# A change to a kernel

A Trainium2 kernel in raw Bass. Each change is traced through the code before it is run; then its result is given, and at the end why.

## The inputs

From the reference program:

~~~python
D_MODEL = 1024
BATCH = 1
SEQ = 256
DEPTH = 2
CHUNK = 64
N_MIXERS = 2
N_LAYERS_A = (DEPTH + 1) // 2
N_LAYERS_B = DEPTH // 2
SGU_BLOCK = 128
SGU_WIDTH = 2 * D_MODEL
SGU_GROUPS = 16
SGU_GROUP_DIM = SGU_WIDTH // SGU_GROUPS
RWKV_HEAD_DIM = 64
RWKV_HEADS = D_MODEL // RWKV_HEAD_DIM
DECAY_LORA = 64
AAA_LORA = 64
MV_LORA = 32
GATE_LORA = 128
FFN_HIDDEN = 4 * D_MODEL
RMS_EPS = 1e-6
LN_EPS = 1e-5
GN_EPS = 64e-5
DEPTH_2 = 1
ATTN_HEADS = 8
HEAD_DIM = 64
ATTN_WIDTH = ATTN_HEADS * HEAD_DIM
Q_BLOCK = 128
POOL_WINDOWS = (2, 4, 8, 16)
POOL_GROUPS = len(POOL_WINDOWS)
POOL_WIDTH = D_MODEL - ATTN_WIDTH
POOL_GROUP_DIM = POOL_WIDTH // POOL_GROUPS
IN_WIDTH = 3 * ATTN_WIDTH + ATTN_HEADS + POOL_WIDTH
N_EXPERT_GROUPS = 4
EXPERTS_PER_GROUP = 8
TOP_K_EXPERT = 2
D_EXPERT = 256
N_MOD = 6
EPS = 1e-6
NEG_INF = -1e30
FGATE_BIAS_INIT = 3.0
_drawn_inputs = setup_inputs
def setup_inputs(seed=0):
    out = dict(first_inputs(seed))
    for name, value in second_inputs(seed + 1).items():
        if name != "x":
            out[name + "_2"] = value
    return out
def setup_inputs(seed=0):
    import zlib
    import numpy as np
    out = dict(_drawn_inputs(seed))
    spreads = {}
    factors = {'sgu_b_in': 4.034,
     'sgu_ln_g': 3.485,
     'sgu_ln_b': 6.029,
     'rwkv_w_lora_a': 8.0,
     'rwkv_w_lora_b': 8.0,
     'rwkv_a0': 3.892,
     'rwkv_k_k': 4.035,
     'rwkv_k_a': 3.482,
     'rwkv_ln_g': 4.721,
     'rwkv_ln_b': 7.67,
     'norm_mix_g_2': 8.0,
     'norm_ffn_g_2': 4.723,
     'norm_final_g_2': 8.534,
     'b_fgate_2': 37.508,
     'pool_scale_2': 2.828,
     'b_router_group_2': 8.0,
     'b_router_expert_2': 8.0}
    for name, (base, spread) in spreads.items():
        noise = np.random.default_rng([zlib.crc32(name.encode()), seed]).standard_normal(out[name].shape)
        drawn = base * np.exp(spread * noise) if base else spread * noise
        out[name] = __import__('jax').numpy.asarray(drawn.astype(out[name].dtype))
    for name, factor in factors.items():
        out[name] = (out[name] * factor).astype(out[name].dtype)
    return out
~~~

## The kernel

This version passes the check below. Parts that the changes do not touch are left out, as marked.

~~~python
from contextlib import ExitStack
import numpy as np
import concourse.bass as bass
from concourse import mybir
F32 = mybir.dt.float32
F32R = mybir.dt.float32r
ALU = mybir.AluOpType
ACT = mybir.ActivationFunctionType
AX = mybir.AxisListType
P = 128
SEQ, D = 256, 1024
TT = SEQ // P
# ... lines 13 to 17 left out
CH = 64
NCH = SEQ // CH
# ... lines 20 to 63 left out
def shape_constants():
# ... lines 65 to 69 left out
    t = np.arange(P)[:, None] % CH
    s = np.arange(CH)[None, :]
# ... lines 72 to 81 left out
    put("not_chunk_start", np.broadcast_to((np.arange(SEQ) % CH != 0) * 1.0, (P, SEQ)))
# ... lines 83 to 87 left out
    one = (np.arange(HEADS)[:, None] == np.arange(D)[None, :] // HD).astype(np.float32)
    return np.concatenate([one, np.zeros_like(one), one])
def pool_matrices():
    out = np.zeros((PG, SEQ, SEQ), np.float32)
    for g, w in enumerate(WINDOWS):
# ... lines 93 to 103 left out
    rows = np.zeros((P, 2 + AH // 2))
# ... lines 105 to 120 left out
def build(nc, a, out):
    with ExitStack() as ctx:
        sems = {}
        def sem(name):
            if name not in sems:
                sems[name] = ctx.enter_context(nc.semaphore(name))
            return sems[name]
# ... lines 128 to 155 left out
        def tiles(ap, k=KT):
# ... lines 157 to 288 left out
        r_level, r_X = [None, *spare[:4], r_M], spare[5]
        r_Q = spare[4].rearrange("p t h s -> p (t h s)")[:, 0:1024].rearrange("p (i h s) -> p i h s", i=4, h=8)
# ... lines 291 to 309 left out
        ps = ctx.enter_context(nc.psum_tensor("ps", [P, 8, 512], F32))
# ... lines 311 to 472 left out
        def _(pool):
# ... lines 474 to 493 left out
            pool.tensor_copy(r_Y.rearrange("p t h (s two) -> p (t h) s two", two=2)[:, :, :, 0],
                             cc("ident64").rearrange("p (s two) -> p s two", two=2)[:, :, 0].unsqueeze(1
                             ).to_broadcast([P, TT * HEADS, CH // 2])).then_inc(sem("level_masked"), 1)
            def of_level(lv):
                for t in range(TT):
                    if lv == 1:
                        pool.wait_ge(sem("mat_done"), 4 * t + 1)
                    mask = cc("level_lower", CH * (lv - 1), CH).unsqueeze(1).to_broadcast([P, HEADS // 2, CH])
                    for part in range(2):
                        hs = slice(HEADS // 2 * part, HEADS // 2 * (part + 1))
                        ins = pool.tensor_tensor(r_level[lv][:, t, hs, :], r_M[:, t, hs, :], mask, ALU.mult)
# ... lines 505 to 509 left out
            for name in ("Arb", "Aak", "Ark"):
# ... lines 511 to 514 left out
                for part in range(4):
                    some = all_heads[:, HEADS // 2 * part:HEADS // 2 * (part + 1), :]
                    ins = pool.tensor_tensor(some, some, cc(mask).unsqueeze(1).to_broadcast([P, HEADS // 2, CH]), ALU.mult)
# ... lines 518 to 524 left out
        def _(act):
            def hi(n, i=0, per=0):
# ... lines 527 to 536 left out
                act.activation(whi[n % RING][:, :], raw[n % RING][:, :], ACT.Copy).then_inc(hi_done, 1)
# ... lines 538 to 564 left out
            def gains(m, dst, gain, shift=None, js=range(KT)):
                for j in js:
# ... lines 567 to 569 left out
                    if shift is None:
                        ins = act.activation(dst[:, j, :], src, ACT.Copy, scale=gain(j))
# ... lines 572 to 578 left out
            def hi_part(n, k):
# ... lines 580 to 582 left out
                act.activation(whi[n][:, at], raw[n][:, at], ACT.Copy).then_inc(hi_done if k == 3 else sem("hi_part"), 1)
# ... lines 584 to 615 left out
            def gate_hi(q):
# ... lines 617 to 619 left out
                act.activation(Ah[:, 512 * (q % 2):512 * (q % 2) + 512], ps[:, 4 + q % 4, :], ACT.Copy
# ... lines 621 to 627 left out
            def ffn(layer, n):
# ... lines 629 to 655 left out
                if layer == 1:
# ... lines 657 to 660 left out
                    for odd in range(2):
                        act.activation(wf_part(0, odd), w_f, ACT.Copy).then_inc(sem("c_sigmoid"), 1)
# ... lines 663 to 666 left out
                act.activation(one_less[:, 0:24], mu[:, 24:48], ACT.Copy, scale=-1.0, bias=1.0).then_inc(sem("lora_mid"), 1)
                act.activation(one_less[:, 24:32], col[:, COL["k_a"]:COL["k_a"] + 8], ACT.Copy, scale=-1.0, bias=1.0
                               ).then_inc(sem("lora_mid"), 1)
                for i in range(ROUNDS):
# ... lines 671 to 674 left out
                    for at, w, p in ((0, 64, 3), (64, 64, 4), (128, 128, 5)):
                        now, past = r_la[:, i, at:at + w], r_la_past[:, i, at:at + w]
                        act.activation(past, now, ACT.Copy, scale=mu[:, 8 * p + i:8 * p + i + 1])
                        ins = act.activation(now, now, ACT.Copy, scale=one_less[:, 8 * p + i - 24:8 * p + i - 23])
                    ins.then_inc(sem("lora_weights"), 1)
            def rwkv():
# ... lines 681 to 683 left out
                def high(p):
                    for q in range(4):
                        act.wait_ge(sem("xs"), 4 * p + q + 1)
                        if p and q < 3:
                            act.wait_ge(sem("mixed_free"), 3 * (p - 1) + q + 1)
                        elif p:
                            act.wait_ge(used, MIX + 4 * p)
                        act.activation(Hh[:, 512 * q:512 * (q + 1)], slot(4)[:, 512 * q:512 * (q + 1)], ACT.Copy
                                       ).then_inc(sem("xs_hi"), 1)
                high(0)
                act.wait_ge(sem("lora_mm"), 1)
                act.activation(r_mid[0:64, :], ps[0:64, 2, 0:SEQ], ACT.Tanh).then_inc(sem("lora_mid"), 1)
                act.activation(r_mid[64:128, :], ps[64:128, 2, 0:SEQ], ACT.Copy).then_inc(sem("lora_mid"), 1)
                act.wait_ge(sem("lora_mm"), 2)
                act.activation(gsig, ps[:, 3, 0:SEQ], ACT.Sigmoid).then_inc(sem("g_sigmoid"), 1)
                for m, (dst, bias) in enumerate(((r_sg, "w0"), (r_a, "a0"))):
                    for q in range(4):
                        act.wait_ge(sem("lora2_mm"), q + 1)
                        for j in (2 * q, 2 * q + 1):
                            ins = act.activation(dst[:, j, :], ps[:, 4 * (1 - m) + q, 256 * (j % 2):256 * (j % 2 + 1)],
                                                 ACT.Sigmoid, bias=colv(bias, j))
                        ins.then_inc(sem("lora_sigmoid"), 1)
                act.dma_start(r_headrows, a["head_rows"]).then_inc(sem("headrows_in"), 16)
                def k_copies(c):
                    act.wait_ge(used, MIX + c + 1)
                    src = ps[:, 4 + c, :].rearrange("p (f n) -> p f n", f=2)
                    act.activation(r_k[:, 2 * c:2 * c + 2, :], src, ACT.Copy)
                    for f in range(2):
                        j = 2 * c + f
                        act.activation(r_kk[:, j, :], src[:, f, :], ACT.Copy, scale=colv("k_k", j))
                        ins = act.activation(r_squares[:, j, :], src[:, f, :], ACT.Square, scale=colv("k_k", j))
                    ins.then_inc(sem("rwkv_copied"), 1)
                    hi(MIX + c + 4)
                def r_copies(c):
                    act.wait_ge(used, MIX + 4 + c + 1)
                    act.activation(r_r[:, 2 * c:2 * c + 2, :], ps[:, 4 + c, :].rearrange("p (f n) -> p f n", f=2),
                                   ACT.Copy).then_inc(sem("rwkv_copied"), 1)
                    hi(MIX + 4 + c + 4)
                for c in range(3):
                    k_copies(c)
                high(1)
                k_copies(3)
                act.wait_ge(sem("cum_excl"), 1)
                act.activation(slot(5), slot(5), ACT.Exp, scale=-KAPPA).then_inc(sem("decay"), 1)
                act.wait_ge(sem("kk_sum_mm"), 1)
                act.activation(r_norm, ps[0:3 * HEADS, 3, 0:SEQ], ACT.Sqrt).then_inc(sem("root"), 1)
                for c in range(3):
                    r_copies(c)
                high(2)
                r_copies(3)
                act.wait_ge(sem("rinv_mm"), 4)
                act.dma_start(r_gb, a["rwkv_g_lora_b"][0]).then_inc(sem("headrows_in"), 16)
                act.wait_ge(sem("xs"), 12)
                act.activation(slot(1), slot(6), ACT.Exp, scale=KAPPA).then_inc(sem("decay"), 1)
                act.wait_ge(sem("k_products"), 1)
                for j in range(KT):
                    ins = act.activation(r_a[:, j, :], r_a[:, j, :], ACT.Identity, scale=colv("k_a", j),
                                         bias=one_less[:, 24 + j:25 + j])
                ins.then_inc(sem("decay"), 1)
                act.wait_ge(sem("decay"), 2)
                act.activation(slot(6), slot(6), ACT.Exp, scale=-KAPPA).then_inc(sem("decay"), 1)
                for half in range(2):
                    act.wait_ge(used, MIX + 8 + 2 * half + 2)
                    for t in range(TT):
                        act.activation(r_v[:, t, 512 * half:512 * (half + 1)], ps[:, 4 + 2 * half + t, :], ACT.Copy
                                       ).then_inc(sem("rwkv_copied"), 1)
                for step, (name, t, first) in enumerate(MATRIX_STEPS[:5]):
                    if name == "M":
                        continue
                    act.wait_ge(sem("mat_mm"), step + 1)
                    for q in range(4):
                        if name == "B" and q % 2 == 0:
                            act.wait_ge(sem("mat_done"), 4 * t + q // 2 + 2)
                        src = ps[:, first + q, :].rearrange("p (h w s) -> p h w s", h=4, w=2)
                        if name == "B":
                            ins = act.activation(r_Arb[:, t, quarter(q), :], src[:, :, 1, :], ACT.Copy)
                        else:
                            ins = act.activation(r_Aark[:, t, quarter(q), :, :], src, ACT.Copy)
                        ins.then_inc(sem("mat_copied"), 1)
                def turned(n):
                    act.wait_ge(sem("turned_mm"), n + 1)
                    return ps[:, 6 + n % 2, :]
                def by_heads(q):
# ... lines 767 to 774 stand in the diff
                def turned_kt(q):
                    act.activation(r_ktm[:, q // 2, by_heads(q), :], turned(4 + q).rearrange("p (h s) -> p h s", h=8),
                                   ACT.Copy).then_inc(sem("turned"), 1)
                def turned_at(q):
                    act.activation(r_AU[:, q // 2, by_heads(q), 0, :], turned(8 + q).rearrange("p (h s) -> p h s", h=8),
                                   ACT.Copy).then_inc(sem("turned"), 1)
                def gate(q):
                    act.activation(r_gT[:, 2 * q:2 * q + 2, :], turned(12 + q).rearrange("p (f n) -> p f n", f=2), ACT.Copy
                                   ).then_inc(sem("turned"), 1)
                def bonus_part(q):
                    src = turned(16 + q).rearrange("p (f n) -> p f n", f=2)
                    for f in range(2):
                        ins = act.activation(r_B[:, 2 * q + f, :], src[:, f, :], ACT.Identity, bias=colv("ln_b", 2 * q + f))
                    ins.then_inc(sem("turned"), 1)
                def turned_U(q):
                    act.activation(r_AU[:, q // 2, by_heads(q), 1, :], turned(20 + q).rearrange("p (h s) -> p h s", h=8),
                                   ACT.Copy).then_inc(sem("turned"), 1)
                for q in range(4):
                    turned_bt(q)
                for lv, other in ((1, turned_kt), (2, turned_at), (3, gate), (4, bonus_part), (5, turned_U)):
                    product_q(lv, 0)
                    product_q(lv, 1)
                    other(0)
                    product_q(lv, 2)
                    other(1)
                    product_q(lv, 3)
                    other(2)
                    other(3)
                for b in range(8):
                    t, q = b // 4, b % 4
                    act.wait_ge(sem("PS_mm"), b + 1)
                    act.activation(r_PS[:, t, 4 * q:4 * q + 4, :, :],
                                   ps[:, (b + 4) % 8, :].rearrange("p (h w s) -> p h w s", h=4, w=2), ACT.Copy
                                   ).then_inc(sem("PS"), 1)
                for c in range(2):
                    hi(FIRST["rwkv_o"] + c)
                for pair in ((0, 1), (2, 3)):
                    for b in pair:
                        act.wait_ge(sem("y_mm"), b + 1)
                        act.activation(r_sq[:, 512 * b:512 * (b + 1)], ps[:, (b + 2) % 4, :], ACT.Square
                                       ).then_inc(sem("y_sq"), 1)
                    for b in pair:
                        act.wait_ge(sem("gn_var"), b + 1)
                        act.activation(gst[:, 32 + 8 * b:40 + 8 * b], gst[:, 64 + 8 * b:72 + 8 * b], ACT.Sqrt, bias=gn_eps,
                                       scale=1.0 / HD).then_inc(sem("gn_std"), 1)
                for q in range(4):
                    act.wait_ge(sem("y_gated"), q + 1)
                    act.activation(ChT[:, 2 * q:2 * q + 2, :], ps[:, 4 + q, :].rearrange("p (f n) -> p f n", f=2), ACT.Copy
                                   ).then_inc(sem("y_hi"), 1)
                for c in range(2, 4 + AHEAD):
                    hi(FIRST["rwkv_o"] + c)
            ffn(0, FIRST["ffn0"])
            def gates_and_mixer():
                act.wait_ge(sem("ada_used"), 27)
                act.dma_start(gates[:, 0, :], a["b_ada_2"][:, 2 * D:3 * D].to_broadcast([P, D])
                              ).then_inc(sem("gate_in"), 16)
                act.dma_start(gates[:, 1, :], a["b_ada_2"][:, 5 * D:6 * D].to_broadcast([P, D])
                              ).then_inc(sem("gate_in"), 16)
                for t in range(TT):
                    act.wait_ge(x_part, 4 * 3 + 2 * t + 2)
                    act.activation(tiles(slot(4), 2)[:, 0, :], Xv[:, t, :], ACT.Square, scale=D ** -0.5,
                                   accum_out=ss_first[:, t:t + 1]).then_inc(sem("norm_ss"), 1)
                    act.wait_ge(sem("scaled_x"), t + 1)
                    act.activation(tiles(slot(4), 2)[:, 1, :], scaled_x[:, t, :], ACT.Square, scale=D ** -0.5,
                                   accum_out=ss[:, t:t + 1]).then_inc(sem("norm_ss"), 1)
                    act.wait_ge(sem("norm_ss"), first_sum(t) + 1)
                    act.wait_ge(sem("eps_first"), t + 1)
                    act.activation(std[:, t:t + 1], ss[:, t:t + 1], ACT.Sqrt, bias=eps_first[:, t:t + 1]
                                   ).then_inc(sem("norm_std"), 1)
                for t in range(TT):
                    act.activation(std_first[:, t:t + 1], ss_first[:, t:t + 1], ACT.Sqrt, bias=eps
                                   ).then_inc(sem("norm_std"), 1)
                act.wait_ge(sem("modcol"), 2)
                for j in range(KT):
                    if j % 2 == 0:
                        act.wait_ge(sem("norm_tp"), 4 * 4 + j // 2 + 1)
                    src = ps[:, 4 + j // 2, 256 * (j % 2):256 * (j % 2 + 1)]
                    ins = act.activation(HhT[:, j, :], src, ACT.Identity, scale=gain2[:, j:j + 1], bias=modcol[:, j:j + 1])
                    if j % 2 == 0:
                        act.activation(src, src, ACT.Identity, scale=gain2[:, j:j + 1], bias=modcol[:, j:j + 1])
# ... lines 855 to 860 left out
                for c in range(4):
                    act.wait_ge(used, IN + c + 1)
                    act.activation((qT if c < 2 else kT)[:, 2 * (c % 2):2 * (c % 2) + 2, :],
                                   ps[:, 4 + c, :].rearrange("p (f n) -> p f n", f=2), ACT.Copy,
# ... lines 865 to 881 left out
                def token_copies(dst, first):
                    for t in range(TT):
                        act.activation(dst[:, t, :], ps[:, first + t, :], ACT.Copy).then_inc(sem("in2_copied"), 1)
                def pool_high(g):
                    act.wait_ge(sem("pmix_mm"), g + 1)
                    act.activation(C2hT[:, 4 + g, :], ps[:, 6 + g % 2, SEQ:2 * SEQ], ACT.Copy, scale=colv("pool_scale", g)
# ... lines 888 to 905 left out
                for j in range(2):
                    act.wait_ge(sem("att_tp"), j + 1)
                    act.activation(C2h[:, 512 * j:512 * (j + 1)], ps[:, 6 + j, :], ACT.Copy).then_inc(sem("c2_hi"), 1)
# ... lines 909 to 967 left out
        def _(dve):
# ... lines 969 to 1041 left out
            dve.memset(tiles(wsT, SG)[CH:P, :, 0:CH], 0.0).then_inc(sem("ws_masked"), 1)
# ... lines 1043 to 1156 left out
            def rwkv():
# ... lines 1158 to 1234 left out
                do(dve.tensor_copy(wend.rearrange("p (j c) -> p j c", c=NCH), r_cum[:, :, CH - 1:SEQ:CH]))
# ... lines 1236 to 1248 left out
                def wide(ap):
                    return ap.unsqueeze(1).to_broadcast([P, 8, CH])
# ... lines 1251 to 1254 left out
                def all_heads(ap):
                    return ap.unsqueeze(1).unsqueeze(1).to_broadcast([P, 2, KT, CH])
# ... lines 1257 to 1260 left out
                for step in range(4):
# ... lines 1262 to 1267 left out
                    else:
                        y = by_parity(r_Y, t)[:, :, :, 1:CH:2]
                        for g in range(2):
                            src = ps[:, first + 2 * g:first + 2 * g + 2, :].rearrange("p q (j s) -> p (q j) s", s=2 * CH)
                            dve.tensor_tensor(y[:, g, :, :], src[:, :, 1:CH:2],
                                              all_heads(cc("pair_upper"))[:, g, :, 1:CH:2], ALU.mult
                                              ).then_inc(sem("mat_done"), 1)
                        dve.wait_ge(sem("mat_done"), 4 * t + 3)
                        dve.tensor_tensor(y, y, all_heads(cc("ident64"))[:, :, :, 1:CH:2], ALU.add
# ... lines 1277 to 1291 left out
                def packed(bank, lv):
                    return ps[:, bank, 0:8 * CH // 2].rearrange("p (h b s) -> p h b s", h=8, s=2 ** lv)
# ... lines 1294 to 1314 left out
                for lv in range(1, 6):
                    def y_part(i):
                        t, g = i // 2, i % 2
                        dve.wait_ge(sem("invY_mm"), 4 * (lv - 1) + i + 1)
                        for rows in ((slice(0, P),) if lv < 5 else (slice(0, CH // 2), slice(CH, 3 * CH // 2))):
# ... lines 1320 to 1328 left out
                def state(c, bank):
                    dve.wait_ge(sem("H_mm"), c + 1)
                    decay = wend.rearrange("p (j c) -> p j c", c=NCH)[:, :, c:c + 1].to_broadcast([P, KT, HD])
                    dve.tensor_tensor(r_Z[:, (c + 1) % 2, :, :], ps[:, bank, :].rearrange("p (j v) -> p j v", j=KT), decay,
                                      ALU.mult).then_inc(sem("Z"), 1)
                def carry(c, banks):
                    dve.wait_ge(sem("GR_mm"), c)
                    for half, bank in enumerate(banks):
                        js = slice(4 * half, 4 * half + 4)
                        rt = r_rt[:, js, CH * c:CH * (c + 1)]
                        src = ps[:, bank, :].rearrange("p (j w s) -> p j w s", j=4, w=2)
                        dve.tensor_tensor(rt, src[:, :, 0, :], rt, ALU.add)
                        ins = dve.tensor_tensor(r_GT[:, c, js, :], src[:, :, 1, :],
                                                cc("ident64").unsqueeze(1).to_broadcast([P, 4, CH]), ALU.add)
# ... lines 1343 to 1348 left out
                rt = r_rt[:, :, CH * 3:CH * 4]
# ... lines 1350 to 1524 left out
            def moe():
# ... lines 1526 to 1710 left out
                for n, b in enumerate((0, 2, 1, 3)):
# ... lines 1712 to 1738 left out
        def _(pe):
# ... lines 1740 to 1749 left out
            def feature_tiles(n, bank, xh, xl, wait_k=None):
                wh, wl = piece(whi, n, KT), piece(wlo, n, KT)
                for f in range(2):
                    for k in range(KT):
# ... lines 1754 to 1756 left out
                        ins = mm3(ps[:, bank, 256 * f:256 * (f + 1)], wh[:, k, c], wl[:, k, c],
                                  xh[:, k, :], xl[:, k, :], k == 0, k == KT - 1)
                return ins
            def first_tiles(n, bank, xh, xl, wait_k=None, free=None):
                wh, wl = piece(whi, n, KT), piece(wlo, n, KT)
                for k in range(KT):
                    if wait_k:
                        wait_k(k)
                    if k == 0:
                        pe.matmul(ps[:, bank, :], zeros, zero_cols, start=True, stop=False, skip_group_check=True)
                    for f in range(2):
                        c = slice(P * f, P * (f + 1))
                        ins = mm3(ps[:, bank, 256 * f:256 * (f + 1)], wh[:, k, c], wl[:, k, c],
# ... lines 1770 to 1773 left out
            def token_tiles(n, bank, xh, xl, half, wait_k=None, ts=range(TT)):
                wh, wl = piece(whi, n, 4), piece(wlo, n, 4)
                for t in ts:
                    for k in range(4):
# ... lines 1778 to 1780 left out
                        ins = mm3(ps[:, bank + t, :], xh[:, 4 * half + k, c], xl[:, 4 * half + k, c],
# ... lines 1782 to 1796 left out
            def idle(n, bank):
                for _ in range(n):
                    pe.matmul(ps[:, bank, :], zeros, zero_cols, start=True, stop=True, skip_group_check=True)
# ... lines 1800 to 1944 left out
            def rwkv():
                norm(2)
                pe.wait_ge(sem("lora_weights"), KT)
                for bank, c in ((2, slice(0, 128)), (3, slice(128, 256))):
                    for k in range(KT):
                        if bank == 2 and k % 2 == 0:
                            pe.wait_ge(sem("norm_hi"), 4 * 2 + k // 2 + 1)
                        pe.matmul(ps[:, bank, 0:SEQ], r_la[:, k, c], r_h[:, k, :], start=k == 0, stop=False,
                                  skip_group_check=True)
                        ins = pe.matmul(ps[:, bank, 1:SEQ], r_la_past[:, k, c], r_h[:, k, 0:SEQ - 1], start=False,
# ... lines 1955 to 2007 left out
                def matrix(step):
# ... lines 2009 to 2025 left out
                    for j in range(KT):
                        for g in range(2):
                            f = slice(HD * g, HD * (g + 1))
                            for c in (2 * t, 2 * t + 1):
                                tok, rows = slice(CH * c, CH * (c + 1)), slice(CH * (c % 2), CH * (c % 2 + 1))
                                if name == "M":
                                    ins = pe.matmul(ps[rows, first + g, CH * j:CH * (j + 1)], r_at[f, j, tok],
                                                    r_bt[f, j, tok], start=True, stop=True)
                                else:
                                    left = r_bt if name == "B" else r_kt
                                    ins = pe.matmul(ps[rows, first + 2 * g + j // 4, P * (j % 4):P * (j % 4 + 1)],
                                                    left[f, j, tok], r_art[f, :, j, tok], start=True, stop=True)
                    ins.then_inc(sem("mat_mm"), 1)
                turns = [0]
                def turn(product):
                    n = turns[0]
                    turns[0] += 1
                    if n >= 2:
                        pe.wait_ge(sem("turned"), n - 1)
                    product(ps[:, 6 + n % 2, :]).then_inc(sem("turned_mm"), 1)
                def token_major(src, q):
                    def product(bank):
                        for j in range(4 * (q % 2), 4 * (q % 2) + 4):
                            ins = pe.transpose(bank[:, P * (j % 4):P * (j % 4 + 1)],
                                               src[:, j, P * (q // 2):P * (q // 2 + 1)], ident)
                        return ins
                    turn(product)
                def gate_features(q):
                    if q == 0:
                        pe.wait_ge(sem("headrows_in"), 32)
                        pe.wait_ge(sem("g_sigmoid"), 1)
                    def product(bank):
                        for f in range(2):
                            j = 2 * q + f
                            ins = pe.matmul(bank[:, SEQ * f:SEQ * (f + 1)], r_gb[:, P * j:P * (j + 1)], gsig,
                                            start=True, stop=True)
                        return ins
                    turn(product)
                def bonus_features(q):
                    if q == 0:
                        pe.wait_ge(sem("v_parts"), 4)
                    def product(bank):
                        for f in range(2):
                            j = 2 * q + f
                            for t in range(TT):
                                ins = pe.transpose(bank[:, SEQ * f + P * t:SEQ * f + P * (t + 1)],
                                                   r_bv[:, t, P * j:P * (j + 1)], ident)
                        return ins
                    turn(product)
                def masked_values(g):
                    if g == 0:
                        pe.wait_ge(sem("mat_masked"), 3)
                        pe.wait_ge(sem("v_parts"), 8)
                    def product(bank):
                        for h, rows, at in units(g):
                            ins = pe.matmul(bank[rows, at], r_Aak[rows, g // 2, h, :],
                                            r_v[rows, g // 2, HD * h:HD * (h + 1)], start=True, stop=True)
                        return ins
                    turn(product)
                for step in range(6):
                    matrix(step)
                pe.wait_ge(sem("mat_copied"), 12)
                for q in range(4):
                    token_major(r_bt, q)
                def units(g):
                    for h in range(8 * (g % 2), 8 * (g % 2) + 8):
                        for half in range(2):
                            yield h, slice(CH * half, CH * (half + 1)), slice(CH * (h % 8), CH * (h % 8 + 1))
                def unit_blocks(i):
                    for j in range(KT):
                        for half in range(2):
                            yield 2 * j + i % 2, slice(CH * half, CH * (half + 1)), slice(CH // 2 * j, CH // 2 * (j + 1))
                def blocks(ap, lv, odd):
                    return ap.rearrange("p (b two s) -> p b two s", two=2, s=2 ** lv)[:, :, odd, :]
                pe.wait_ge(sem("mat_done"), 10)
                for lv in range(1, 6):
                    def q_part(i):
                        if lv > 1:
                            pe.wait_ge(sem("invY"), 4 * (lv - 2) + i + 1)
                        else:
# ... lines 2106 to 2113 stand in the diff
                        pe.wait_ge(sem("invQ"), 4 * (lv - 1) + i + 1)
                        pe.wait_ge(sem("invX"), 4 * (lv - 1) + i + 1)
                        if lv > 1 or i >= 2:
                            pe.wait_ge(sem("invY"), 4 * (lv - 1) + i - 1)
                        else:
                            pe.wait_ge(sem("mat_done"), 12)
                        for n, (h, rows, at) in enumerate(unit_blocks(i)):
                            ins = pe.matmul(ps[rows, 2 + i % 2, at], r_X[rows, i // 2, h, :],
                                            r_Q[rows, i, n // 2, :], start=True, stop=True)
                        ins.then_inc(sem("invY_mm"), 1)
                    other = (None, lambda q: token_major(r_kt, q), lambda q: token_major(r_at, q), gate_features,
# ... lines 2125 to 2132 stand in the diff
                    q_part(3)
                    y_part(2)
                    other(2)
                    y_part(3)
                    other(3)
                def chunk(c):
                    return c // 2, slice(CH * (c % 2), CH * (c % 2 + 1)), slice(CH * c, CH * (c + 1))
                def head(h):
                    return slice(HD * (h % 2), HD * (h % 2 + 1)), h // 2
                for b in range(8):
                    t, q = b // 4, b % 4
                    if q == 0:
                        pe.wait_ge(sem("invY"), 18 + 2 * t)
                        pe.wait_ge(sem("turned"), 24)
                    for i in range(4):
                        h = 4 * q + i
                        for c in (2 * t, 2 * t + 1):
                            _, rows, _ = chunk(c)
                            if c == 0:
                                o, right = ps[rows, (b + 4) % 8, P * i + CH:P * (i + 1)], r_AU[rows, t, h, 1, :]
                            else:
                                o, right = ps[rows, (b + 4) % 8, P * i:P * (i + 1)], r_AU[rows, t, h, :, :]
                            ins = pe.matmul(o, r_Y[rows, t, h, :], right, start=True, stop=True)
                    ins.then_inc(sem("PS_mm"), 1)
                def cleared(bank):
                    pe.matmul(ps[:, bank, :], zeros, zero_cols, start=True, stop=False, skip_group_check=True)
                def added(c, bank, last):
                    t, rows, _ = chunk(c)
                    cleared(bank)
                    for h in range(HEADS):
                        f, j = head(h)
                        o = ps[f, bank, HD * j:HD * (j + 1)]
                        pe.matmul(o, r_btm[rows, t, h, :], r_PS[rows, t, h, 1, :], start=False, stop=False,
                                  skip_group_check=True)
                        ins = pe.matmul(o, r_ktm[rows, t, h, :], r_v[rows, t, HD * h:HD * (h + 1)], start=False, stop=last,
                                        skip_group_check=True)
                    return ins
                def carried(c, bank):
                    pe.wait_ge(sem("Z"), c)
                    pe.wait_ge(sem("GR"), c)
                    pe.wait_ge(sem("scan_part"), 2 * c - 1)
                    for h in range(HEADS):
                        f, j = head(h)
                        ins = pe.matmul(ps[f, bank, HD * j:HD * (j + 1)], r_GT[f, c, j, :], r_Z[f, c % 2, j, :],
                                        start=False, stop=True, skip_group_check=True)
                    ins.then_inc(sem("H_mm"), 1)
                def carry(c, banks):
                    t, rows, _ = chunk(c)
                    for h in range(HEADS):
                        f, j = head(h)
                        o = ps[f, banks[j // 4], P * (j % 4):P * (j % 4 + 1)]
                        ins = pe.matmul(o, r_PS[rows, t, h, 0, :], r_Arbb[rows, t, h, :, :], start=True, stop=True)
                    ins.then_inc(sem("GR_mm"), 1)
                def outputs(t, banks):
                    for bank in banks:
                        cleared(bank)
                    for h in range(HEADS):
                        at = slice(HD * (h // 2), HD * (h // 2 + 1))
                        for c in (2 * t, 2 * t + 1):
                            _, rows, _ = chunk(c)
                            pe.matmul(ps[rows, banks[h % 2], at], r_Arb[rows, t, h, :], r_PS[rows, t, h, 1, :],
                                      start=False, stop=False, skip_group_check=True)
                        for c in (2 * t, 2 * t + 1):
                            _, rows, _ = chunk(c)
                            ins = pe.matmul(ps[rows, banks[h % 2], at], r_Ark[rows, t, h, :],
                                            r_v[rows, t, HD * h:HD * (h + 1)], start=False, stop=c == 0,
                                            skip_group_check=True)
                    return ins
                def outputs_carried(c, banks):
                    _, rows, tok = chunk(c)
                    pe.wait_ge(sem("Z"), c)
                    pe.wait_ge(sem("GR"), c)
                    pe.wait_ge(sem("scan_part"), 4 if c > 1 else 2)
                    for h in range(HEADS):
                        f, j = head(h)
                        ins = pe.matmul(ps[rows, banks[h % 2], HD * j:HD * (j + 1)], r_rt[f, j, tok],
                                        r_Z[f, c % 2, j, :], start=False, stop=True, skip_group_check=True)
                        if c % 2 and h >= HEADS - 2:
                            ins.then_inc(sem("y_mm"), 1)
                pe.wait_ge(sem("PS"), 4)
# ... lines 2213 to 2561 left out
~~~

## The check

Each version is built for the chip and then run in the instruction-level simulator with its race detector on. The run must end, and the outputs must be finite and agree with the reference within bounds. A version can fail by a data race, a semaphore race, a deadlock, NaN or inf, wrong values, a read of memory that it has not written, or a refusal by the build. The simulator fills memory that was never written with NaN and refuses most reads of bytes that still belong to an earlier tile.

## Change 1, to the kernel above

~~~diff
--- before.py
+++ after.py
@@ -767,8 +767,11 @@
                     return slice(8 * (q % 2), 8 * (q % 2 + 1))
                 def product_q(lv, i):
                     act.wait_ge(sem("invQ_mm"), 4 * (lv - 1) + i + 1)
-                    act.activation(r_Q[:, i].rearrange("p h s -> p (h s)"), ps[:, i % 2, 0:8 * CH // 2], ACT.Copy
-                                   ).then_inc(sem("invQ"), 1)
+                    src, other_half = (ps[:, bank, 0:8 * CH // 2].rearrange("p (h s) -> p h s", h=8)
+                                       for bank in (i % 2, 4 + i % 2))
+                    act.activation(r_Q[:, i, 0::2, :], src[:, 0::2, :], ACT.Copy)
+                    act.activation(r_Q[0:CH, i, 1::2, :], other_half[CH:2 * CH, 1::2, :], ACT.Copy)
+                    act.activation(r_Q[CH:2 * CH, i, 1::2, :], other_half[0:CH, 1::2, :], ACT.Copy).then_inc(sem("invQ"), 1)
                 def turned_bt(q):
                     act.activation(r_btm[:, q // 2, by_heads(q), :], turned(q).rearrange("p (h s) -> p h s", h=8), ACT.Copy
                                    ).then_inc(sem("turned"), 1)
@@ -2106,8 +2109,9 @@
                             pe.wait_ge(sem("mat_done"), i // 2 * 4 + 4)
                         if lv < 5:
                             pe.wait_ge(sem("level_masked"), 2 * (lv - 1) + i // 2 + 3)
-                        for h, rows, at in unit_blocks(i):
-                            ins = pe.matmul(ps[rows, i % 2, at], r_level[lv][rows, i // 2, h, :],
+                        for n, (h, rows, at) in enumerate(unit_blocks(i)):
+                            to = slice(CH, 2 * CH) if (n + n // 2) % 2 else slice(0, CH)
+                            ins = pe.matmul(ps[to, i % 2 if n // 2 % 2 == 0 else 4 + i % 2, at], r_level[lv][rows, i // 2, h, :],
                                             blocks(r_Y[rows, i // 2, h, :], lv, 1), start=True, stop=True)
                         ins.then_inc(sem("invQ_mm"), 1)
                     def y_part(i):
@@ -2125,8 +2129,8 @@
                              bonus_features, masked_values)[lv]
                     q_part(0)
                     q_part(1)
+                    other(0)
                     y_part(0)
-                    other(0)
                     q_part(2)
                     y_part(1)
                     other(1)
~~~

### Trace

1. Inventory. Hunk 1: `product_q` replaces one ACT copy from bank `i % 2` by three: even blocks from bank `i % 2`, odd blocks from bank `4 + i % 2` with the partition halves swapped; `invQ` is incremented on the third only. Hunk 2: `q_part` sends each block to bank `i % 2` or `4 + i % 2`, and to partition half `to`. Hunk 3: PE issues `other(0)` before `y_part(0)` in each level.

2. Do writer and reader agree on placement? `unit_blocks` yields j in 0..7 and half in 0..1, so n = 2j + half and n // 2 = j. `(n + n // 2) % 2` equals (half + j) % 2.
   - j=0: half 0 to partitions 0-63, half 1 to 64-127, bank `i % 2`.
   - j=1 (n=2,3): n=2 gives 3 % 2 = 1, so half 0 to 64-127; n=3 gives 4 % 2 = 0, so half 1 to 0-63, bank `4 + i % 2`.
   - j=7 (n=14,15): 21 is odd, 22 even; swapped again.

   ACT takes `r_Q[0:CH, i, 1::2, :]` from `other_half[CH:2 * CH, 1::2, :]`, which is half 0, and the mirror for half 1. Columns are `CH // 2 * j`, the h index of the rearranged view. Values and shapes agree: [P,4,32], [64,4,32] twice. Only even blocks of the first bank and odd blocks of the second are read, and all of them are written.

3. Operands. ACT may read and write PSUM/SBUF; the partition starts are 0 and 64 with 64 partitions. The Trainium skill does not say that ScalarE forbids input and output starting at different partitions. On PE, row tile 0 with output at 64 already occurs in `matrix` (`r_bt[f, j, tok]` to `ps[rows, ...]`, f and rows independent).

4. Do two row tiles meet in one bank and quadrant? The Trainium skill's "PSUM — Partial Sum Buffer" page reports a collision in that case. Bank `i % 2` receives row tile 0 at 0-63 and row tile 1 at 64-127. Bank `4 + i % 2` receives row tile 0 at 64-127 and row tile 1 at 0-63. Each bank × quadrant has one source row tile; the separate bank keeps them apart. Each matmul is a complete `start=True, stop=True` group, so clearing bits loses no pending sum.

5. Are banks 4 and 5 free at level 1? `first` values are left out, but `turn` writes banks 6 and 7 right after `mat_copied` 12, and `y_part` waits `mat_done` 12 for banks 2 and 3 while the levels start at `mat_done` 10. That fits a last matrix step in banks 0-3, drained by DVE in order as 9..12. Any step in 4-7 is earlier: its ACT copies are within `mat_copied` 12, its DVE reads before count 10. Both waits precede `q_part(0)`.

6. Reuse inside the levels. `q_part(2)` rewrites banks 0 and 4 after `y_part(0)`, which waits `invQ` 4(lv-1)+1. ScalarE is strict FIFO, so the third copy's increment follows the first two. `q_part(3)` follows `y_part(1)`; the next level's `q_part(0)` follows `y_part(2)`, count 4(lv-1)+3. For lv=1: 1, 2, 3; for lv=5: 17, 18, 19. `r_Q[:, i]` is rewritten only after the new `invQ_mm`, behind the old `y_part(i)` on PE.

7. Any other user of banks 4 and 5? Printed PE work in the levels is `other` (6, 7) and `y_part` (2, 3). Afterwards `PS_mm` b=0 writes bank 4 and b=1 bank 5, after `turned` 24 and after `y_part(3)` waited `invQ` 20. Closed by either.

8. Does the new order of `other(0)` hang? ACT issues products 0 and 1, then `other(0)`, then product 2. PE now issues q0, q1, other(0), y0, q2. For lv=1, n=4 waits `turned` 3; for lv=5, n=20 waits 19. Those come from the previous group's third turn, before any wait of this level. No cycle with ACT.

9. Inner waits of `other(0)`. Level 3 waits `headrows_in` 32 and `g_sigmoid`, both issued by ACT before. Level 4 waits `v_parts` 4; level 5 waits `v_parts` 8 and `mat_masked` 3. If DVE produced `v_parts` after that level's `y_part(0)`, PE would now block it. The producer lines are left out; nothing printed shows such a dependence. `mat_masked` appears to belong to Pool's masking; its incrementing line is left out too.

10. Weighing. The riskiest new access is `q_part` into banks 4 and 5, closed by `pe.wait_ge(sem("mat_copied"), 12)` with `mat_done` 10 at the start and by `y_part`'s `invQ` wait later. The remaining risk is a hang through the unseen producer of `v_parts`. The forecast is that the version passes.

Verdict before the run: it passes the check (chance of passing: 79 in 100).

### Result

The version passed the check. It also gave the right result on a Trainium2 chip.

## Why change 1 passed

A near version failed with a data race:

~~~text
PsumBankConflict: PSUM bank conflict (core 0): PE WRITE(ps) and the earlier PE WRITE(ps) both use PSUM bank 0, partitions 64-95, and nothing orders them: the earlier instruction is PE instruction #2792 and engine PE is only synchronized with PE instructions through #2782. PSUM collision: two Tensor Engine matmuls from different row tiles (stationary operands at SBUF partitions 64 and 0, tiling mode 64x64) write the same PSUM bank quadrant (partitions 64-127 and 64-127) without ordering. The PE array runs different row tiles of one tiling mode concurrently; on trn2 this is NRT error 1004 (PSUM_COLLISION) at 4 or more fp32 columns per matmul and silently wrong sums at 1-2 columns.
[cut]
~~~

From that version to this one:

~~~diff
--- before.py
+++ after.py
@@ -768,8 +768,9 @@
                 def product_q(lv, i):
                     act.wait_ge(sem("invQ_mm"), 4 * (lv - 1) + i + 1)
-                    src = ps[:, i % 2, 0:8 * CH // 2].rearrange("p (h s) -> p h s", h=8)
+                    src, other_half = (ps[:, bank, 0:8 * CH // 2].rearrange("p (h s) -> p h s", h=8)
+                                       for bank in (i % 2, 4 + i % 2))
                     act.activation(r_Q[:, i, 0::2, :], src[:, 0::2, :], ACT.Copy)
-                    act.activation(r_Q[0:CH, i, 1::2, :], src[CH:2 * CH, 1::2, :], ACT.Copy)
-                    act.activation(r_Q[CH:2 * CH, i, 1::2, :], src[0:CH, 1::2, :], ACT.Copy).then_inc(sem("invQ"), 1)
+                    act.activation(r_Q[0:CH, i, 1::2, :], other_half[CH:2 * CH, 1::2, :], ACT.Copy)
+                    act.activation(r_Q[CH:2 * CH, i, 1::2, :], other_half[0:CH, 1::2, :], ACT.Copy).then_inc(sem("invQ"), 1)
                 def turned_bt(q):
                     act.activation(r_btm[:, q // 2, by_heads(q), :], turned(q).rearrange("p (h s) -> p h s", h=8), ACT.Copy
@@ -2111,5 +2112,5 @@
                         for n, (h, rows, at) in enumerate(unit_blocks(i)):
                             to = slice(CH, 2 * CH) if (n + n // 2) % 2 else slice(0, CH)
-                            ins = pe.matmul(ps[to, i % 2, at], r_level[lv][rows, i // 2, h, :],
+                            ins = pe.matmul(ps[to, i % 2 if n // 2 % 2 == 0 else 4 + i % 2, at], r_level[lv][rows, i // 2, h, :],
                                             blocks(r_Y[rows, i // 2, h, :], lv, 1), start=True, stop=True)
                         ins.then_inc(sem("invQ_mm"), 1)
~~~

The easiest break is two row tiles writing one PSUM bank and quadrant. In `q_part`, an even j sends half 0 to partitions 0-63 and half 1 to 64-127; an odd j swaps them through `to`. If both kinds share bank `i % 2`, partitions 64-127 receive half 1 of an even j (stationary at 64) and half 0 of an odd j (stationary at 0), with nothing between them.

The near version did that with `ps[to, i % 2, at]`. Its message names bank 0, stationary operands at 64 and 0, and partitions 64-127.

The line that prevents it is `i % 2 if n // 2 % 2 == 0 else 4 + i % 2`: each bank × quadrant then gets one row tile only within a `q_part`. ACT matches it by reading `src` for even blocks and `other_half` for odd ones. Before the change, output partitions equalled `rows`, so each quadrant also had one row tile.

The deciding rule stands in the message and on the skill page "PSUM — Partial Sum Buffer": two TensorE writes from different row tiles of one tiling mode into one bank × quadrant collide when nothing orders them. Disjoint columns do not help.

Reuse of banks 4 and 5 is held by `y_part`'s `invQ` wait. At level 1 `mat_copied` 12 and `mat_done` 10 precede it; the banks of the last matrix steps are left out.

The trace in hindsight. The forecast was right. Step 4 decided it: it lists the row tile for each half of both banks and says that "the separate bank keeps them apart", which is exactly what the near version's run shows. Step 5 inferred the last matrix step's banks ("That fits a last matrix step in banks 0-3") from left-out `first` values, and step 9 left the producer of `v_parts` open. The pass settles both for the simulator: no race on banks 4 and 5 and no hang after moving `other(0)`. Step 3's doubt over ScalarE writing partitions other than those it reads is settled by the right result on the chip.

To carry over. When a change swaps output partition halves for some matmuls, list for each PSUM bank and quadrant which stationary start partitions write it; two different row tiles of one tiling mode with no ordering between them collide even on disjoint columns.
